# Pooling and spatial-gating mixer layer with SwiGLU feed-forward and DeepNorm

A Trainium2 kernel in raw Bass for eight cores, and a series of changes to it. Each change is traced through the code, then its result is given.

Each core handles 8192 tokens as 16 blocks of 512. A block is projected, pooled, gated, mixed and normalised, and then goes through the feed-forward, whose `ffn` slots also carry the next block's mixer work. Weights for the feed-forward stream through seven slots of `ring`, rows of x and h sit in the eight slots of `hr`, and matmul results rotate over eight PSUM banks. `Sched` records tasks per engine and derives most semaphore waits from declared buffer names: a read waits for the last writer on any engine, while a compute task that overwrites a buffer skips waits for earlier tasks of its own engine. Names listed under `excl` count as both read and written, so they always wait for the last writer.

## The reference

~~~python
import math
import jax, jax.numpy as jnp
from jax import lax
import numpy as np
D_MODEL = 1024
BATCH = 32
SEQ = 2048
DEPTH = 1
MIX_WIDTH = D_MODEL
POOL_WIDTH = MIX_WIDTH // 2
POOL_WINDOWS = (2, 4, 8, 16)
POOL_GROUPS = len(POOL_WINDOWS)
POOL_CH = POOL_WIDTH // POOL_GROUPS
SGU_WIDTH = MIX_WIDTH - POOL_WIDTH
SGU_HEADS = 4
SGU_HD = SGU_WIDTH // SGU_HEADS
CHUNK = 128
IN_COLS = POOL_WIDTH + 2 * SGU_WIDTH
D_FF = int(math.ceil((8 * D_MODEL / 3) / 256) * 256)
LN_EPS = 1e-5
DEEPNORM_ALPHA = float((2.0 * DEPTH) ** 0.25)
DEEPNORM_BETA = float((8.0 * DEPTH) ** -0.25)
kernel_name = "hybrid_pool_sgu_deepnorm_layer"
def layer_norm(x, g, b):
    xf = x.astype(jnp.float32)
    mu = jnp.mean(xf, axis=-1, keepdims=True)
    var = jnp.mean(jnp.square(xf - mu), axis=-1, keepdims=True)
    out = (xf - mu) * lax.rsqrt(var + LN_EPS)
    return (out * g.astype(jnp.float32) + b.astype(jnp.float32)).astype(x.dtype)
def causal_multiscale_pool(xp):
    S = xp.shape[1]
    xf = xp.astype(jnp.float32)
    cs0 = jnp.pad(jnp.cumsum(xf, axis=1), ((0, 0), (1, 0), (0, 0)))
    pos = jnp.arange(1, S + 1, dtype=jnp.int32)
    outs = []
    for g, w in enumerate(POOL_WINDOWS):
        sl = slice(g * POOL_CH, (g + 1) * POOL_CH)
        c = cs0[..., sl]
        lower = jnp.pad(c, ((0, 0), (w - 1, 0), (0, 0)))[:, :S]
        cnt = jnp.minimum(pos, w).astype(jnp.float32)[None, :, None]
        outs.append((c[:, 1:] - lower) / cnt - xf[..., sl])
    return jnp.stack(outs, axis=2)
def spatial_gating(z, ln_g, ln_b, w_s, b_s):
    B, S, _ = z.shape
    u, v = z[..., :SGU_WIDTH], z[..., SGU_WIDTH:]
    v = layer_norm(v, ln_g, ln_b)
    v = v.reshape(B, S // CHUNK, CHUNK, SGU_HEADS, SGU_HD)
    mask = jnp.tril(jnp.ones((CHUNK, CHUNK), dtype=w_s.dtype))
    ws = w_s * mask[None]
    mixed = jnp.einsum('hts,bnshd->bnthd', ws, v)
    mixed = mixed + jnp.transpose(b_s)[None, None, :, :, None]
    return u * mixed.reshape(B, S, SGU_WIDTH)
def swiglu_ffn(h, w_gate_up, w_down):
    gu = jnp.einsum('bsd,df->bsf', h, w_gate_up)
    gate, up = gu[..., :D_FF], gu[..., D_FF:]
    return jnp.einsum('bsf,fd->bsd', jax.nn.silu(gate) * up, w_down)
def setup_inputs(seed: int = 0) -> dict:
    key = jax.random.key(seed)
    ks = jax.random.split(key, 16)
    f32 = jnp.float32
    def nrm(k, shape, scale):
        return jax.random.normal(k, shape, f32) * scale
    return {
        "x": jax.random.normal(ks[0], (BATCH, SEQ, D_MODEL), f32),
        "w_in": nrm(ks[1], (DEPTH, D_MODEL, IN_COLS), D_MODEL ** -0.5),
        "pool_w": nrm(ks[2], (DEPTH, POOL_GROUPS, POOL_CH, POOL_CH), POOL_CH ** -0.5),
        "pool_scale": 1.0 + nrm(ks[3], (DEPTH, POOL_WIDTH), 0.1),
        "sgu_ln_g": 1.0 + nrm(ks[4], (DEPTH, SGU_WIDTH), 0.01),
        "sgu_ln_b": nrm(ks[5], (DEPTH, SGU_WIDTH), 0.01),
        "sgu_w": nrm(ks[6], (DEPTH, SGU_HEADS, CHUNK, CHUNK), CHUNK ** -0.5),
        "sgu_b": 1.0 + nrm(ks[7], (DEPTH, SGU_HEADS, CHUNK), 0.01),
        "w_out": nrm(ks[8], (DEPTH, MIX_WIDTH, D_MODEL), MIX_WIDTH ** -0.5 * DEEPNORM_BETA),
        "ln1_g": 1.0 + nrm(ks[9], (DEPTH, D_MODEL), 0.01),
        "ln1_b": nrm(ks[10], (DEPTH, D_MODEL), 0.01),
        "w_gate_up": nrm(ks[11], (DEPTH, D_MODEL, 2 * D_FF), D_MODEL ** -0.5),
        "w_down": nrm(ks[12], (DEPTH, D_FF, D_MODEL), D_FF ** -0.5 * DEEPNORM_BETA),
        "ln2_g": 1.0 + nrm(ks[13], (DEPTH, D_MODEL), 0.01),
        "ln2_b": nrm(ks[14], (DEPTH, D_MODEL), 0.01),
    }
def reference(x, w_in, pool_w, pool_scale, sgu_ln_g, sgu_ln_b, sgu_w, sgu_b,
              w_out, ln1_g, ln1_b, w_gate_up, w_down, ln2_g, ln2_b):
    B, S, _ = x.shape
    alpha = jnp.asarray(DEEPNORM_ALPHA, dtype=x.dtype)
    for l in range(DEPTH):
        proj = jnp.einsum('bsd,dc->bsc', x, w_in[l])
        xp = proj[..., :POOL_WIDTH]
        zg = jax.nn.gelu(proj[..., POOL_WIDTH:], approximate=False)
        pooled = causal_multiscale_pool(xp)
        pool_out = jnp.einsum('bsgc,gcd->bsgd', pooled, pool_w[l].astype(jnp.float32))
        pool_out = (pool_out.reshape(B, S, POOL_WIDTH) * pool_scale[l]).astype(x.dtype)
        sgu_out = spatial_gating(zg, sgu_ln_g[l], sgu_ln_b[l], sgu_w[l], sgu_b[l])
        mix = jnp.concatenate([pool_out, sgu_out], axis=-1)
        mix = jnp.einsum('bsc,cd->bsd', mix, w_out[l])
        h = layer_norm(alpha * x + mix, ln1_g[l], ln1_b[l])
        x = layer_norm(alpha * h + swiglu_ffn(h, w_gate_up[l], w_down[l]), ln2_g[l], ln2_b[l])
    return x
~~~

## The kernel

This version passes the check below.

~~~python
import numpy as np
from contextlib import ExitStack
import concourse.bass as bass
import concourse.mybir as mybir
from concourse.bass_utils import run_bass_kernel_spmd
F32 = mybir.dt.float32
BF16 = mybir.dt.bfloat16
AF = mybir.ActivationFunctionType
ALU = mybir.AluOpType
N_CORES = 8
D = 1024
SEQ = 2048
TOK = 4 * SEQ
NBLK = TOK // 128
NMT = NBLK // 4
DFF = 2816
NJ = DFF // 128
IN_COLS = 1536
ALPHA = float(2.0 ** 0.25)
EPS = 1e-5
WINDOWS = (2, 4, 8, 16)
H_RING = 8
DN_GROUPS = (4, 4, 4, 4, 4, 2)
class Sched:
    ENGS = ("pe", "act", "dve", "pool", "sp")
    def __init__(self, eng_sems, dma_sems):
        self.eng_sems = eng_sems
        self.dma_sems = dma_sems
        self.count = {e: 0 for e in self.ENGS}
        self.prog = {e: [] for e in self.ENGS}
        self.waited = {e: {} for e in self.ENGS}
        self.last_write = {}
        self.reads = {}
        self.dma_rr = {q: 0 for q in dma_sems}
        self.dma_cnt = {q: [0] * len(dma_sems[q]) for q in dma_sems}
    def _need(self, eng, tok, raw, strict):
        sem, val, prod, is_dma = tok
        if not strict and not is_dma and prod == eng and not raw:
            return None
        if self.waited[eng].get(id(sem), 0) >= val:
            return None
        return tok
    def _deps(self, eng, reads, writes, strict=False):
        toks = []
        for b in reads:
            t = self.last_write.get(b)
            if t is not None and self._need(eng, t, True, strict):
                toks.append(t)
        for b in writes:
            t = self.last_write.get(b)
            if t is not None and self._need(eng, t, False, strict):
                toks.append(t)
            for t in self.reads.get(b, ()):
                if self._need(eng, t, False, strict):
                    toks.append(t)
        best = {}
        for sem, val, prod, is_dma in toks:
            k = id(sem)
            if k not in best or best[k][1] < val:
                best[k] = (sem, val)
        return list(best.values())
    def _emit_waits(self, eng, waits):
        for sem, val in waits:
            self.waited[eng][id(sem)] = max(self.waited[eng].get(id(sem), 0), val)
            self.prog[eng].append(("wait", sem, val))
    def _commit(self, tok, reads, writes):
        for b in reads:
            self.reads.setdefault(b, []).append(tok)
        for b in writes:
            self.last_write[b] = tok
            self.reads[b] = []
    def task(self, eng, fn, reads=(), writes=(), excl=()):
        reads = list(reads) + list(excl)
        writes = list(writes) + list(excl)
        self._emit_waits(eng, self._deps(eng, reads, writes))
        self.count[eng] += 1
        tok = (self.eng_sems[eng], self.count[eng], eng, False)
        self.prog[eng].append(("op", fn, self.eng_sems[eng], 1))
        self._commit(tok, reads, writes)
        return tok
    def dma(self, q, out, in_, reads=(), writes=()):
        waits = self._deps(q, reads, writes, strict=True)
        i = self.dma_rr[q]
        self.dma_rr[q] = (i + 1) % len(self.dma_sems[q])
        sem = self.dma_sems[q][i]
        prev = self.dma_cnt[q][i]
        if prev > 0 and self.waited[q].get(id(sem), 0) < prev:
            waits.append((sem, prev))
        self._emit_waits(q, waits)
        self.dma_cnt[q][i] = prev + 16
        tok = (sem, prev + 16, None, True)
        def fn(e, out=out, in_=in_):
            return e.dma_start(out=out, in_=in_)
        self.prog[q].append(("op", fn, sem, 16))
        self._commit(tok, reads, writes)
        return tok
    def final_wait(self, eng, toks):
        best = {}
        for sem, val, prod, is_dma in toks:
            k = id(sem)
            if k not in best or best[k][1] < val:
                best[k] = (sem, val)
        self._emit_waits(eng, list(best.values()))
    def run(self, eng, handle):
        for item in self.prog[eng]:
            if item[0] == "wait":
                handle.wait_ge(item[1], item[2])
            else:
                item[1](handle).then_inc(item[2], item[3])
def build_nc():
    nc = bass.Bass("TRN2", target_bir_lowering=False)
    def din(name, shape):
        return nc.dram_tensor(name, list(shape), F32, kind="ExternalInput").ap()
    x_d = din("x", [TOK, D])
    xT_d = din("xT", [NMT, 128, 8, 512])
    wv_d = din("wv", [128, 8, 512])
    wu_d = din("wu", [128, 8, 512])
    wpT_d = din("wpT", [128, 4, 1024])
    poolw_d = din("pool_w", [128, 4, 128])
    scaleB_d = din("scaleB", [128, 512])
    sgT_d = din("sgu_gT", [128, 4])
    sbB_d = din("sgu_bB", [128, 512])
    swT_d = din("sgu_wT", [128, 4, 128])
    bsB_d = din("sgu_bsB", [128, 4, 128])
    wout_d = din("w_out", [128, 8, D])
    g1B_d = din("ln1_gB", [128, D])
    b1B_d = din("ln1_bB", [128, D])
    wgu_d = din("w_gate_up", [NJ, 128, 8, 256])
    wdn_d = din("w_down", [2, 128, NJ, 512])
    g2B_d = din("ln2_gB", [128, D])
    b2B_d = din("ln2_bB", [128, D])
    ident_d = din("c_ident", [128, 128])
    triu_d = din("c_triu", [128, 4, 128])
    icf_d = din("c_icfirst", [128, 4, 16])
    out_d = nc.dram_tensor("out", [TOK, D], F32, kind="ExternalOutput").ap()
    scr_gu = nc.dram_tensor("scr_gu", [NJ, 128, 8, 256], BF16, kind="Internal").ap()
    scr_dn = nc.dram_tensor("scr_dn", [2, 6, 128, 4, 512], BF16, kind="Internal").ap()
    with ExitStack() as es:
        def sb(name, shape, dt):
            return es.enter_context(nc.sbuf_tensor("sb_" + name, list(shape), dt))
        wv = sb("wv", [128, 8, 512], BF16)
        wu = sb("wu", [128, 8, 512], BF16)
        wp = sb("wp", [128, 8, 512], BF16)
        wout = sb("wout", [128, 8, D], BF16)
        g1B = sb("g1B", [128, D], F32)
        b1B = sb("b1B", [128, D], F32)
        g2B = sb("g2B", [128, D], F32)
        b2B = sb("b2B", [128, D], F32)
        wsT = sb("wsT", [128, 4, 128], BF16)
        sgT = sb("sgT", [128, 4], F32)
        bias = sb("bias", [128, 4, 128], F32)
        icf = sb("icf", [128, 4, 16], F32)
        ident = sb("ident", [128, 128], BF16)
        LR = 16
        lnst = sb("lnst", [128, LR, 16], F32)
        mhalf = sb("mhalf", [128, 1], F32)
        xT = sb("xT", [128, 8, 512], BF16)
        gvr = sb("gvr", [128, 2, 512], F32)
        vh = sb("vh", [128, 4, 512], BF16)
        xp = sb("xp", [128, 4, 528], F32)
        pA = sb("pA", [128, 528], F32)
        pB = sb("pB", [128, 528], F32)
        pC = sb("pC", [128, 16], F32)
        t1r = sb("t1r", [128, 2, 512], F32)
        gur = sb("gur", [128, 2, 512], F32)
        mixT = sb("mixT", [128, 8, 512], BF16)
        hr = sb("hr", [128, H_RING, D], F32)
        HB = 4
        hbr = sb("hbr", [128, HB, D], BF16)
        hT = sb("hT", [128, 8, 512], BF16)
        SIL = 2
        silr = sb("silr", [128, SIL, 512], F32)
        aT = sb("aT", [128, NJ, 512], BF16)
        RING = 7
        ring = sb("ring", [128, RING, 2048], BF16)
        ps = es.enter_context(nc.psum_tensor("ps", [128, 8, 512], F32))
        eng_sems = {e: es.enter_context(nc.semaphore("sem_" + e)) for e in Sched.ENGS}
        dma_sems = {q: [es.enter_context(nc.semaphore(f"dsem_{q}{i}")) for i in range(8)]
                    for q in ("sp", "pool")}
        S = Sched(eng_sems, dma_sems)
        from collections import deque
        free_banks = deque(range(8))
        def bank():
            b = free_banks.popleft()
            free_banks.append(b)
            return b
        def bank_hold():
            return free_banks.popleft()
        def bank_release(b):
            free_banks.append(b)
        def bn(b):
            return f"psb{b}"
        ln_ctr = [0]
        def ln_new():
            r = ln_ctr[0] % LR
            ln_ctr[0] += 1
            return r
        def ln_stats(r, c, src, name):
            S.task("dve", lambda v: v.bn_stats(out=lnst[:, r, 6 * c:6 * c + 6], in_=src),
                   reads=[name], writes=[f"lnst{r}_{c}"])
        def ln_fin(r, nch):
            S.task("dve", lambda v: v.bn_aggr(out=lnst[:, r, 12:14],
                                              in_=lnst[:, r, 0:6 * nch].rearrange("p (c s) -> p c s", s=6)),
                   reads=[f"lnst{r}_{c}" for c in range(nch)], writes=[f"lnmv{r}"])
            S.task("dve", lambda v: v.tensor_scalar(out=lnst[:, r, 14:15], in0=lnst[:, r, 13:14], scalar1=EPS,
                                                    scalar2=None, op0=ALU.add),
                   reads=[f"lnmv{r}"], writes=[f"lnve{r}"])
            S.task("pool", lambda g: g.tensor_tensor(out=lnst[:, r, 15:16], in0=lnst[:, r, 14:15], in1=mhalf[:],
                                                     op=ALU.pow),
                   reads=[f"lnve{r}", "mhalf"], writes=[f"lnrs{r}"])
        def ln_apply(r, src, gB_, bB_, name, gname, bname):
            S.task("dve", lambda v: v.scalar_tensor_tensor(out=src, in0=src, scalar=lnst[:, r, 12:13], in1=gB_,
                                                           op0=ALU.subtract, op1=ALU.mult),
                   reads=[name, f"lnmv{r}", gname], writes=[name])
            S.task("dve", lambda v: v.scalar_tensor_tensor(out=src, in0=src, scalar=lnst[:, r, 15:16], in1=bB_,
                                                           op0=ALU.mult, op1=ALU.add),
                   reads=[name, f"lnrs{r}", bname], writes=[name])
        def load_xT(mt, k0=0, k1=8):
            if mt < NMT:
                S.dma("pool", xT[:, k0:k1, :], xT_d[mt, :, k0:k1, :],
                      writes=[n_ for n_, lo in (("xTa", 0), ("xTb", 4)) if k0 <= lo < k1])
        def load_x(gb, after=()):
            if gb < NBLK:
                s = gb % H_RING
                S.dma("sp", hr[:, s, :], x_d[gb * 128:(gb + 1) * 128, :], reads=list(after), writes=[f"h{s}"])
        NG = len(DN_GROUPS)
        chunks = [(half, kg) for half in range(2) for kg in range(NG)]
        NS = NJ + len(chunks)
        issued = [0]
        slot_of = {}
        def ring_ap(i, s):
            if i < NJ:
                return ring[:, s, :], wgu_d[i].rearrange("p k c -> p (k c)"), scr_gu[i].rearrange("p k c -> p (k c)")
            half, kg = chunks[i - NJ]
            nk = DN_GROUPS[kg]
            return (ring[:, s, 0:512 * nk], wdn_d[half, :, 4 * kg:4 * kg + nk, :].rearrange("p k c -> p (k c)"),
                    scr_dn[half, kg, :, 0:nk, :].rearrange("p k c -> p (k c)"))
        def from_f32(mt, i):
            return mt == 0 or (mt == 1 and i % 2 == 0)
        def issue_to(n):
            while issued[0] < min(n, NMT * NS):
                mt, i = divmod(issued[0], NS)
                s = issued[0] % RING
                slot_of[mt, i] = s
                dst, src, kept = ring_ap(i, s)
                if from_f32(mt, i):
                    S.dma("pool", dst, src, writes=[f"ring{s}"])
                else:
                    S.dma("sp", dst, kept, reads=[f"scr{i}"], writes=[f"ring{s}"])
                issued[0] += 1
        def keep(mt, i):
            if (mt == 0 and i % 2) or (mt == 1 and i % 2 == 0):
                s = slot_of[mt, i]
                src, _, kept = ring_ap(i, s)
                S.dma("sp", kept, src, reads=[f"ring{s}"], writes=[f"scr{i}"])
        wpT_sb = aT[:, 0:8, :].rearrange("p a k -> p (a k)").rearrange("p (g k) -> p g k", g=4)
        def prologue():
            S.task("pool", lambda g: g.memset(mhalf[:], -0.5), writes=["mhalf"])
            for k0, wn in ((0, "wva"), (4, "wvb")):
                load_xT(0, k0, k0 + 4)
                S.dma("pool", wv[:, k0:k0 + 4, :], wv_d[:, k0:k0 + 4, :], writes=[wn])
            S.dma("pool", aT[:, 8, :].rearrange("p (g d) -> p g d", g=4), poolw_d, writes=["aT8"])
            S.dma("pool", wpT_sb, wpT_d, writes=[f"aT{i}" for i in range(8)])
            S.dma("pool", aT[:, 9, :], sbB_d, writes=["aT9"])
            S.dma("pool", wu[:], wu_d, writes=["wu"])
            S.dma("pool", wout[:], wout_d, writes=["wout"])
            S.dma("pool", ident[:], ident_d, writes=["ident"])
            S.dma("sp", t1r[:, 0, :].rearrange("p (h t) -> p h t", h=4), swT_d, writes=["t10"])
            S.dma("sp", t1r[:, 1, :].rearrange("p (h t) -> p h t", h=4), triu_d, writes=["t11"])
            S.dma("sp", gur[:, 1, :], scaleB_d, writes=["gu1"])
            S.dma("sp", gur[:, 0, :].rearrange("p (h t) -> p h t", h=4), bsB_d, writes=["gu0"])
            S.dma("sp", sgT[:], sgT_d, writes=["sgT"])
            S.dma("sp", icf[:], icf_d, writes=["icf"])
            for gb in range(4):
                load_x(gb, after=["wu"])
            S.dma("sp", g1B[:], g1B_d, writes=["g1B"])
            S.dma("sp", b1B[:], b1B_d, writes=["b1B"])
        def v_first():
            bks = [bank() for _ in range(4)]
            for half, (xn, wn) in enumerate((("xTa", "wva"), ("xTb", "wvb"))):
                for b in range(4):
                    def f(t, half=half, b=b):
                        for k in range(4 * half, 4 * half + 4):
                            ins = t.matmul(ps[:, bks[b], :], lhsT=xT[:, k, b * 128:(b + 1) * 128], rhs=wv[:, k, :],
                                           start=(k == 0), stop=(k == 7))
                        return ins
                    S.task("pe", f, reads=[xn, wn], writes=[bn(bks[b])] if half else (),
                           excl=() if half else [bn(bks[b])])
            return bks
        def fold_sgu():
            S.task("dve", lambda v: v.tensor_tensor(out=wsT[:].rearrange("p h t -> p (h t)"), in0=t1r[:, 0, :],
                                                    in1=t1r[:, 1, :], op=ALU.mult),
                   reads=["t10", "t11"], writes=["wsT"])
            b = bank()
            def f_b(t):
                for h in range(4):
                    ins = t.matmul(ps[:, b, h * 128:(h + 1) * 128], lhsT=aT[:, 9, h * 128:(h + 1) * 128],
                                   rhs=wsT[:, h, :], start=True, stop=True)
                return ins
            S.task("pe", f_b, reads=["aT9", "wsT"], excl=[bn(b)])
            S.task("dve", lambda v: v.tensor_tensor(out=bias[:].rearrange("p h t -> p (h t)"), in0=ps[:, b, :],
                                                    in1=gur[:, 0, :], op=ALU.add),
                   reads=["gu0"], excl=[bn(b)], writes=["bias"])
        def fold_pool():
            wpT = wpT_sb
            for kk in range(8):
                b = bank()
                def f_w(t, kk=kk, b=b):
                    for g in range(4):
                        ins = t.matmul(ps[:, b, g * 128:(g + 1) * 128], lhsT=wpT[:, g, kk * 128:(kk + 1) * 128],
                                       rhs=aT[:, 8, g * 128:(g + 1) * 128], start=True, stop=True)
                    return ins
                S.task("pe", f_w, reads=[f"aT{i}" for i in range(9)], excl=[bn(b)])
                S.task("dve", lambda v, kk=kk, b=b: v.tensor_tensor(out=wp[:, kk, :], in0=ps[:, b, :],
                                                                    in1=gur[:, 1, :], op=ALU.mult),
                       reads=["gu1"], excl=[bn(b)], writes=[f"wp{kk}"])
        ctx = {}
        psum_ctr = [0]
        def it_v(mt, b, bk0=None):
            c = ctx.setdefault(("v", mt, b), {})
            c["bk"] = bk0
            def pe():
                bk = c["bk"] = bank()
                def f(t):
                    for k in range(8):
                        ins = t.matmul(ps[:, bk, :], lhsT=xT[:, k, b * 128:(b + 1) * 128], rhs=wv[:, k, :],
                                       start=(k == 0), stop=(k == 7))
                    return ins
                S.task("pe", f, reads=["xTa", "xTb", "wva", "wvb"], excl=[bn(bk)])
            def post():
                bk, s2 = c["bk"], b % 2
                S.task("act", lambda a: a.activation(out=gvr[:, s2, :], in_=ps[:, bk, :], func=AF.Gelu),
                       excl=[bn(bk)], writes=[f"gv{s2}"])
                r = c["r"] = ln_new()
                ln_stats(r, 0, gvr[:, s2, :], f"gv{s2}")
                ln_fin(r, 1)
            return (pe if bk0 is None else None), post, 1
        def it_vn(mt, b):
            c = ctx.setdefault(("v", mt, b), {})
            def post():
                r, s2 = c["r"], b % 2
                S.task("dve", lambda v: v.tensor_scalar(out=vh[:, b, :], in0=gvr[:, s2, :], scalar1=lnst[:, r, 12:13],
                                                        scalar2=lnst[:, r, 15:16], op0=ALU.subtract, op1=ALU.mult),
                       reads=[f"gv{s2}", f"lnmv{r}", f"lnrs{r}"], writes=[f"vh{b}"])
            return None, post, 0
        def it_p(mt, g):
            c = {}
            first = (mt % 4 == 0)
            w = WINDOWS[g]
            xn = f"xp{g}"
            def pe():
                bk = c["bk"] = bank()
                def f(t):
                    for k in range(8):
                        ins = t.matmul(ps[:, bk, :], lhsT=wp[:, k, g * 128:(g + 1) * 128], rhs=xT[:, k, :],
                                       start=(k == 0), stop=(k == 7))
                    return ins
                S.task("pe", f, reads=["xTa", "xTb"] + [f"wp{k}" for k in range(8)], excl=[bn(bk)])
            def post():
                bk = c["bk"]
                if first:
                    S.task("pool", lambda e: e.memset(xp[:, g, 0:16], 0.0), writes=[xn])
                else:
                    S.task("act", lambda a: a.activation(out=xp[:, g, 0:16], in_=xp[:, g, 512:528], func=AF.Copy),
                           reads=[xn], writes=[xn])
                S.task("act", lambda a: a.activation(out=xp[:, g, 16:528], in_=ps[:, bk, :], func=AF.Copy),
                       reads=[xn], excl=[bn(bk)], writes=[xn])
                src, sn = xp[:, g, :], xn
                step, todo = 1, []
                while step < w:
                    todo.append(step)
                    step *= 2
                for i, st in enumerate(todo):
                    lo = 17 - w + sum(todo[:i + 1])
                    dst, dn = ((pA, "pA"), (pB, "pB"))[psum_ctr[0] % 2]
                    psum_ctr[0] += 1
                    S.task("dve", lambda v, src=src, dst=dst, lo=lo, st=st: v.tensor_tensor(
                        out=dst[:, lo:528], in0=src[:, lo:528], in1=src[:, lo - st:528 - st], op=ALU.add),
                        reads=[sn], writes=[dn])
                    src, sn = dst, dn
                S.task("dve", lambda v, src=src: v.scalar_tensor_tensor(
                    out=mixT[:, g, :], in0=src[:, 16:528], scalar=1.0 / w, in1=xp[:, g, 16:528],
                    op0=ALU.mult, op1=ALU.subtract), reads=[sn, xn], writes=[f"mix{g}"])
                if first:
                    S.task("dve", lambda v, src=src: v.tensor_tensor(out=pC[:], in0=src[:, 16:32],
                                                                     in1=icf[:, g, :], op=ALU.mult),
                           reads=[sn, "icf"], writes=["pC"])
                    S.task("dve", lambda v: v.tensor_tensor(out=mixT[:, g, 0:16], in0=pC[:], in1=xp[:, g, 16:32],
                                                            op=ALU.subtract),
                           reads=["pC", xn], writes=[f"mix{g}"])
            return pe, post, 1
        def it_s(mt, h):
            c = {}
            def pe():
                bk = c["bk"] = bank()
                def f(t):
                    for b in range(4):
                        ins = t.matmul(ps[:, bk, b * 128:(b + 1) * 128], lhsT=vh[:, b, h * 128:(h + 1) * 128],
                                       rhs=wsT[:, h, :], start=True, stop=True)
                    return ins
                S.task("pe", f, reads=["vh0", "vh1", "vh2", "vh3", "wsT"], excl=[bn(bk)])
            def post():
                bk, s2 = c["bk"], h % 2
                S.task("dve", lambda v: v.scalar_tensor_tensor(
                    out=t1r[:, s2, :].rearrange("p (b t) -> p b t", b=4),
                    in0=ps[:, bk, :].rearrange("p (b t) -> p b t", b=4), scalar=sgT[:, h:h + 1],
                    in1=bias[:, h, :].unsqueeze(1).to_broadcast([128, 4, 128]), op0=ALU.mult, op1=ALU.add),
                    reads=["sgT", "bias"], excl=[bn(bk)], writes=[f"t1{s2}"])
            return pe, post, 1
        def it_u(mt, h):
            c = {}
            def pe():
                bk = c["bk"] = bank()
                def f(t):
                    for k in range(8):
                        ins = t.matmul(ps[:, bk, :], lhsT=wu[:, k, h * 128:(h + 1) * 128], rhs=xT[:, k, :],
                                       start=(k == 0), stop=(k == 7))
                    return ins
                S.task("pe", f, reads=["xTa", "xTb", "wu"], excl=[bn(bk)])
            def post():
                bk, s2 = c["bk"], h % 2
                S.task("act", lambda a: a.activation(out=gur[:, s2, :], in_=ps[:, bk, :], func=AF.Gelu),
                       excl=[bn(bk)], writes=[f"gu{s2}"])
                S.task("dve", lambda v: v.tensor_tensor(out=mixT[:, 4 + h, :], in0=t1r[:, s2, :], in1=gur[:, s2, :],
                                                        op=ALU.mult),
                       reads=[f"t1{s2}", f"gu{s2}"], writes=[f"mix{4 + h}"])
                if h == 3:
                    load_xT(mt + 1)
            return pe, post, 1
        def it_o(mt, b):
            gb = mt * 4 + b
            hs = gb % H_RING
            c = ctx.setdefault(("o", gb), {})
            def pe():
                bks = c["bk"] = (bank(), bank())
                def f(t):
                    for k in range(8):
                        for n_, b_ in enumerate(bks):
                            ins = t.matmul(ps[:, b_, :], lhsT=mixT[:, k, b * 128:(b + 1) * 128],
                                           rhs=wout[:, k, n_ * 512:(n_ + 1) * 512], start=(k == 0), stop=(k == 7))
                    return ins
                S.task("pe", f, reads=[f"mix{k}" for k in range(8)] + ["wout"], excl=[bn(b_) for b_ in bks])
            def post():
                r = c["r"] = ln_new()
                for n_, b_ in enumerate(c["bk"]):
                    z = hr[:, hs, n_ * 512:(n_ + 1) * 512]
                    S.task("dve", lambda v, z=z, b_=b_: v.scalar_tensor_tensor(
                        out=z, in0=z, scalar=ALPHA, in1=ps[:, b_, :], op0=ALU.mult, op1=ALU.add),
                        reads=[f"h{hs}"], excl=[bn(b_)], writes=[f"h{hs}"])
                    ln_stats(r, n_, z, f"h{hs}")
                ln_fin(r, 2)
            return pe, post, 2
        def it_on(mt, b):
            gb = mt * 4 + b
            hs, hb = gb % H_RING, gb % HB
            c = ctx.setdefault(("o", gb), {})
            def post():
                ln_apply(c["r"], hr[:, hs, :], g1B[:], b1B[:], f"h{hs}", "g1B", "b1B")
                S.task("act", lambda a: a.activation(out=hbr[:, hb, :], in_=hr[:, hs, :], func=AF.Copy),
                       reads=[f"h{hs}"], writes=[f"hb{hb}"])
            return None, post, 0
        def it_t(mt, b):
            hb = (mt * 4 + b) % HB
            c = {}
            def pe():
                bk = c["bk"] = bank()
                pv = ps[:, bk, :].bitcast(BF16)
                def f(t):
                    for k in range(8):
                        ins = t.transpose(pv[:, k * 128:(k + 1) * 128], hbr[:, hb, k * 128:(k + 1) * 128], ident[:])
                    return ins
                S.task("pe", f, reads=[f"hb{hb}", "ident"], excl=[bn(bk)])
            def post():
                bk = c["bk"]
                S.task("act", lambda a: a.activation(
                    out=hT[:, :, b * 128:(b + 1) * 128],
                    in_=ps[:, bk, :].bitcast(BF16).rearrange("p (k t) -> p k t", k=8), func=AF.Copy),
                    excl=[bn(bk)], writes=[f"hT{b}"])
            return pe, post, 1
        sil_ctr = [0]
        out_toks = []
        def it_gu(j, s):
            c = {}
            def pe():
                bg, bu = bank(), bank()
                c["b"] = (bg, bu)
                def f_gu(t):
                    for k in range(8):
                        ins = t.matmul(ps[:, bg, :], lhsT=ring[:, s, 256 * k:256 * k + 128], rhs=hT[:, k, :],
                                       start=(k == 0), stop=(k == 7))
                    for k in range(8):
                        ins = t.matmul(ps[:, bu, :], lhsT=ring[:, s, 256 * k + 128:256 * k + 256], rhs=hT[:, k, :],
                                       start=(k == 0), stop=(k == 7))
                    return ins
                S.task("pe", f_gu, reads=[f"ring{s}", "hT0", "hT1", "hT2", "hT3"], excl=[bn(bg), bn(bu)])
            def post():
                bg, bu = c["b"]
                q = sil_ctr[0] % SIL
                sil_ctr[0] += 1
                S.task("act", lambda a: a.activation(out=silr[:, q, :], in_=ps[:, bg, :], func=AF.Tanh, scale=0.5),
                       excl=[bn(bg)], writes=[f"sil{q}"])
                S.task("dve", lambda v: v.scalar_tensor_tensor(out=silr[:, q, :], in0=silr[:, q, :], scalar=1.0,
                                                               in1=ps[:, bg, :], op0=ALU.add, op1=ALU.mult),
                       reads=[f"sil{q}"], excl=[bn(bg)], writes=[f"sil{q}"])
                S.task("dve", lambda v: v.scalar_tensor_tensor(out=aT[:, j, :], in0=silr[:, q, :], scalar=0.5,
                                                               in1=ps[:, bu, :], op0=ALU.mult, op1=ALU.mult),
                       reads=[f"sil{q}"], excl=[bn(bu)], writes=[f"aT{j}"])
            return pe, post, 2
        def it_ln2(mt, b, r):
            gb = mt * 4 + b
            hs = gb % H_RING
            def post():
                ln_apply(r, hr[:, hs, :], g2B[:], b2B[:], f"h{hs}", "g2B", "b2B")
                out_toks.append(S.dma("sp", out_d[gb * 128:(gb + 1) * 128, :], hr[:, hs, :], reads=[f"h{hs}"]))
            return None, post, 0
        def run_slot(parts):
            pending = []
            used = 0
            for pe, post, nb in parts:
                if pe is not None:
                    if used + nb > len(free_banks):
                        for p in pending:
                            p()
                        pending.clear()
                        used = 0
                    pe()
                    used += nb
                if post is not None:
                    pending.append(post)
            for p in pending:
                p()
        def plan(mt, ln2):
            fill = [[] for _ in range(NS)]
            for b, it in enumerate(ln2):
                fill[1 + 2 * b].append(it)
            m = mt + 1
            if m < NMT:
                if mt:
                    for b in range(4):
                        fill[b].append(it_v(m, b))
                        fill[b + 1].insert(0, it_vn(m, b))
                    for i, g in enumerate((3, 2, 1, 0)):
                        fill[4 + i].append(it_p(m, g))
                    for h in range(4):
                        fill[8 + h].append(it_s(m, h))
                        fill[8 + h].append(it_u(m, h))
                o0 = 13 if mt else 5
                for b in range(4):
                    fill[o0 - 4 + 2 * b].append((None, lambda gb=m * 4 + b: load_x(gb), 0))
                    fill[o0 + 2 * b].append(it_o(m, b))
                    fill[o0 + 1 + 2 * b].insert(0, it_on(m, b))
                for b, s in enumerate((1, 2, 3, 8)):
                    fill[NJ + s].append(it_t(m, b))
            return fill
        def ffn(mt, ln2):
            fill = plan(mt, ln2)
            for j in range(NJ):
                issue_to(mt * NS + j + RING - 1)
                run_slot(fill[j] + [it_gu(j, slot_of[mt, j])])
                keep(mt, j)
            bd = None
            rs = [ln_new() for _ in range(4)]
            for c, (half, kg) in enumerate(chunks):
                issue_to(mt * NS + NJ + c + RING - 1)
                if kg == 0:
                    bd = [bank_hold() for _ in range(4)]
                s = slot_of[mt, NJ + c]
                nk = DN_GROUPS[kg]
                def pe(s=s, kg=kg, bd=bd, nk=nk):
                    def f_dn(t):
                        for kk in range(nk):
                            k = 4 * kg + kk
                            for b in range(4):
                                ins = t.matmul(ps[:, bd[b], :], lhsT=aT[:, k, b * 128:(b + 1) * 128],
                                               rhs=ring[:, s, 512 * kk:512 * kk + 512], start=(k == 0), stop=(k == NJ - 1))
                        return ins
                    S.task("pe", f_dn, reads=[f"ring{s}"] + [f"aT{4 * kg + kk}" for kk in range(nk)],
                           excl=[bn(b_) for b_ in bd])
                post = None
                if kg == NG - 1:
                    def post(bd=bd, half=half):
                        for b in range(4):
                            hs = (mt * 4 + b) % H_RING
                            z = hr[:, hs, half * 512:(half + 1) * 512]
                            S.task("dve", lambda v, z=z, b_=bd[b]: v.scalar_tensor_tensor(
                                out=z, in0=z, scalar=ALPHA, in1=ps[:, b_, :], op0=ALU.mult, op1=ALU.add),
                                reads=[f"h{hs}"], excl=[bn(bd[b])], writes=[f"h{hs}"])
                            bank_release(bd[b])
                        for b in range(4):
                            hs = (mt * 4 + b) % H_RING
                            ln_stats(rs[b], half, hr[:, hs, half * 512:(half + 1) * 512], f"h{hs}")
                            if half == 1:
                                ln_fin(rs[b], 2)
                run_slot(fill[NJ + c] + [(pe, post, 0)])
                keep(mt, NJ + c)
            return [it_ln2(mt, b, rs[b]) for b in range(4)]
        prologue()
        bks = v_first()
        for b in range(4):
            run_slot([it_v(0, b, bks[b])])
            if b:
                run_slot([it_vn(0, b - 1)])
        run_slot([it_vn(0, 3)])
        fold_pool()
        fold_sgu()
        for g in (3, 2, 1, 0):
            run_slot([it_p(0, g)])
        for h in range(4):
            run_slot([it_s(0, h), it_u(0, h)])
        issue_to(RING)
        S.dma("sp", g2B[:], g2B_d, writes=["g2B"])
        S.dma("sp", b2B[:], b2B_d, writes=["b2B"])
        for b in range(4):
            run_slot([it_o(0, b)])
            if b:
                run_slot([it_on(0, b - 1)])
        run_slot([it_v(1, 0), it_on(0, 3)])
        run_slot([it_t(0, 0)])
        run_slot([it_v(1, 1), it_vn(1, 0)])
        run_slot([it_t(0, 1)])
        run_slot([it_v(1, 2), it_vn(1, 1)])
        run_slot([it_t(0, 2)])
        run_slot([it_v(1, 3), it_vn(1, 2)])
        run_slot([it_t(0, 3)])
        run_slot([it_vn(1, 3)])
        for g in (3, 2, 1, 0):
            run_slot([it_p(1, g)])
        for h in range(4):
            run_slot([it_s(1, h), it_u(1, h)])
        ln2 = []
        for mt in range(NMT):
            ln2 = ffn(mt, ln2)
        for it in ln2:
            run_slot([it])
        S.final_wait("sp", out_toks)
        with nc.Block() as block:
            @block.sync
            def _(e):
                S.run("sp", e)
            @block.scalar
            def _(e):
                S.run("act", e)
            @block.vector
            def _(e):
                S.run("dve", e)
            @block.gpsimd
            def _(e):
                S.run("pool", e)
            @block.tensor
            def _(e):
                S.run("pe", e)
    return nc
def _constants():
    c = {}
    c["c_ident"] = np.eye(128, dtype=np.float32)
    triu = (np.arange(128)[:, None] <= np.arange(128)[None, :]).astype(np.float32)
    c["c_triu"] = np.ascontiguousarray(np.broadcast_to(triu[:, None, :], (128, 4, 128)))
    icf = np.zeros((128, 4, 16), np.float32)
    for g, w in enumerate(WINDOWS):
        icf[:, g, :] = (1.0 / np.minimum(np.arange(16) + 1, w).astype(np.float32))[None, :]
    c["c_icfirst"] = icf
    return c
def _bcast(v, n=128):
    v = np.asarray(v, dtype=np.float32).reshape(1, -1)
    return np.ascontiguousarray(np.broadcast_to(v, (n, v.shape[1])))
_NC_CACHE = {}
def kernel(x, w_in, pool_w, pool_scale, sgu_ln_g, sgu_ln_b, sgu_w, sgu_b,
           w_out, ln1_g, ln1_b, w_gate_up, w_down, ln2_g, ln2_b):
    f = lambda a: np.ascontiguousarray(np.asarray(a, dtype=np.float32))
    x = f(x)
    B, Sq, Dm = x.shape
    assert (B, Sq, Dm) == (32, SEQ, D)
    wi = f(w_in)[0]
    def rows(a):
        return f(a.reshape(-1, 128, a.shape[1]).transpose(1, 0, 2))
    gu = f(w_gate_up)[0].reshape(8, 128, 2, NJ, 128)
    shared = {
        "wv": rows(wi[:, 1024:1536]), "wu": rows(wi[:, 512:1024]),
        "wpT": f(wi[:, 0:512].T.reshape(4, 128, D).transpose(1, 0, 2)),
        "pool_w": f(f(pool_w)[0].transpose(1, 0, 2)), "scaleB": _bcast(f(pool_scale)[0]),
        "sgu_gT": f(f(sgu_ln_g)[0].reshape(4, 128).T), "sgu_bB": _bcast(f(sgu_ln_b)[0]),
        "sgu_wT": f(f(sgu_w)[0].transpose(2, 0, 1)),
        "sgu_bsB": _bcast(f(sgu_b)[0]).reshape(128, 4, 128),
        "w_out": rows(f(w_out)[0]), "ln1_gB": _bcast(f(ln1_g)[0]), "ln1_bB": _bcast(f(ln1_b)[0]),
        "w_gate_up": f(gu.transpose(3, 1, 0, 2, 4).reshape(NJ, 128, 8, 256)),
        "w_down": f(f(w_down)[0].reshape(NJ, 128, 2, 512).transpose(2, 1, 0, 3)),
        "ln2_gB": _bcast(f(ln2_g)[0]), "ln2_bB": _bcast(f(ln2_b)[0]),
    }
    shared.update(_constants())
    xs = x.reshape(N_CORES, TOK, D)
    in_maps = []
    for c in range(N_CORES):
        xT = xs[c].reshape(NMT, 512, 8, 128).transpose(0, 3, 2, 1)
        in_maps.append(dict(shared, x=f(xs[c]), xT=f(xT)))
    if "nc" not in _NC_CACHE:
        _NC_CACHE["nc"] = build_nc()
    res = run_bass_kernel_spmd(_NC_CACHE["nc"], in_maps, core_ids=list(range(N_CORES)))
    out = np.stack([np.asarray(r["out"], dtype=np.float32) for r in res.results], axis=0)
    return out.reshape(B, Sq, Dm)
~~~

## The check

Each version is built for the chip and then run in the instruction-level simulator with its race detector on. The run must end, and the outputs must be finite and agree with the reference within bounds. A version can fail by a data race (a PSUM bank conflict among them), a semaphore race, a deadlock, NaN or inf, wrong values, a read of memory that it has not written, or a refusal by the build. The simulator fills memory that was never written with NaN and refuses most reads of bytes that still belong to an earlier tile.

## Change 1, to the kernel above

~~~diff
--- before.py
+++ after.py
@@ -334,7 +334,7 @@
                 r = c["r"] = ln_new()
                 ln_stats(r, 0, gvr[:, s2, :], f"gv{s2}")
                 ln_fin(r, 1)
-            return (pe if bk0 is None else None), post, 1
+            return pe, post, 1
         def it_vn(mt, b):
             c = ctx.setdefault(("v", mt, b), {})
             def post():
@@ -355,7 +355,7 @@
                         ins = t.matmul(ps[:, bk, :], lhsT=wp[:, k, g * 128:(g + 1) * 128], rhs=xT[:, k, :],
                                        start=(k == 0), stop=(k == 7))
                     return ins
-                S.task("pe", f, reads=["xTa", "xTb"] + [f"wp{k}" for k in range(8)], excl=[bn(bk)])
+                S.task("pe", f, reads=["xT"] + [f"wp{k}" for k in range(8)], excl=[bn(bk)])
             def post():
                 bk = c["bk"]
                 if first:
~~~

The change makes `it_v` always return its `pe` step, so the first block recomputes the products `v_first` made, and has `it_p` declare a read of `xT` in place of `xTa` and `xTb`. Two things are to be checked: whether `it_p`'s matmuls stay ordered after the DMA that fills `xT` and before `load_xT` refills it, and whether the bank in `c["bk"]` holds the complete product that the Gelu reads.

Nothing writes a buffer named `xT`, so `_deps` finds no token for `it_p`'s new read. Every `it_p(mt, g)` follows `it_v(mt, 0)` in the PE program, and the declared reads of `xTa` and `xTb` there put the waits for the fill at or before that task. `load_xT(mt + 1)` is emitted by `it_u(mt, 3)`, whose matmuls still read both names and come after the block's four `it_p` tasks. The DMA waits for that task's count. The Trainium skill's page "TensorE: Matmul & The Clock Gate" states that matmuls complete in program order, so `it_p`'s reads have ended too.

`v_first` takes banks 0 to 3, and the four recomputations take 4 to 7. Running `pe` replaces `bk0` through `bk = c["bk"] = bank()`. Its `f` covers all eight `k`, starting at 0, from the same `xT` and `wv`. The Gelu lists that bank under `excl` and waits for the task. Banks 0 to 3 go unread, and `fold_pool` opens them afresh with `start=True`. Both places hold.

Verdict: it passes the check.

Result: the version passed the check.

## Change 2, to the kernel above

~~~diff
--- before.py
+++ after.py
@@ -529,26 +529,28 @@
                     pending.append(post)
             for p in pending:
                 p()
+        NG = len(DN_GROUPS)
+        chunks = [(half, kg) for half in range(2) for kg in range(NG)]
+        NS = NJ + len(chunks)
+        pre_gu = {}
         def plan(mt, ln2):
             fill = [[] for _ in range(NS)]
             for b, it in enumerate(ln2):
                 fill[1 + 2 * b].append(it)
             m = mt + 1
             if m < NMT:
-                if mt:
-                    for b in range(4):
-                        fill[b].append(it_v(m, b))
-                        fill[b + 1].insert(0, it_vn(m, b))
-                    for i, g in enumerate((3, 2, 1, 0)):
-                        fill[4 + i].append(it_p(m, g))
-                    for h in range(4):
-                        fill[8 + h].append(it_s(m, h))
-                        fill[8 + h].append(it_u(m, h))
-                o0 = 13 if mt else 5
                 for b in range(4):
-                    fill[o0 - 4 + 2 * b].append((None, lambda gb=m * 4 + b: load_x(gb), 0))
-                    fill[o0 + 2 * b].append(it_o(m, b))
-                    fill[o0 + 1 + 2 * b].insert(0, it_on(m, b))
+                    fill[b].append(it_v(m, b))
+                    fill[b + 1].insert(0, it_vn(m, b))
+                for i, g in enumerate((3, 2, 1, 0)):
+                    fill[4 + i].append(it_p(m, g))
+                for h in range(4):
+                    fill[8 + h].append(it_s(m, h))
+                    fill[8 + h].append(it_u(m, h))
+                for b in range(4):
+                    fill[9 + 2 * b].append((None, lambda gb=m * 4 + b: load_x(gb), 0))
+                    fill[13 + 2 * b].append(it_o(m, b))
+                    fill[14 + 2 * b].insert(0, it_on(m, b))
                 for b, s in enumerate((1, 2, 3, 8)):
                     fill[NJ + s].append(it_t(m, b))
             return fill
~~~

The change drops the `mt == 0` case from `plan`, so the first `ffn` call also schedules the next block's `it_v`, `it_p`, `it_s` and `it_u`, and it repeats some definitions. Two things are to be checked: whether `xT` holds block 1 when `plan(0, ...)` runs these items, and whether `xp[:, g, 0:16]` receives the preceding block's last columns each time `it_p(1, g)` runs.

Before the loop over `ffn`, the code already runs `it_v(1, b)`, `it_p(1, g)`, `it_s(1, h)` and `it_u(1, h)`. The `post` of `it_u(1, 3)` meets `if h == 3:` and calls `load_xT(2)`. `plan(0, ...)` now lists the same items in slots 0 to 11. The matmuls of `it_v`, `it_p` and `it_u` read `xTa` and `xTb`, last written by that DMA, so they wait for block 2 and use it. The repeated items overwrite `vh` and all eight rows of `mixT`. In slots 13 to 19, `it_o(1, b)` then adds block 2's mix to block 1's rows of x.

The first `it_p(1, g)` copies block 0's tail into `xp[:, g, 0:16]`. The second copies block 1's tail and fills the rest with block 2. The repeated `it_u(1, 3)` loads block 2 again, so `it_p(2, g)` takes block 2's own tail as history.

The redefined `NG`, `chunks` and `NS` keep their values. Every access is still ordered, so the run ends, with wrong values throughout block 1 and at the head of block 2.

Verdict: it gives wrong values.

Result: the version gave wrong values.

~~~text
output 0 (32, 2048, 1024): relative error 1.376e-01 (under 2e-2 is asked for); farthest at (0, 890, 678): 0.42245301604270935 for -2.6592907905578613
~~~

## Change 3, to the kernel above

~~~diff
--- before.py
+++ after.py
@@ -574,8 +574,9 @@
                                 ins = t.matmul(ps[:, bd[b], :], lhsT=aT[:, k, b * 128:(b + 1) * 128],
                                                rhs=ring[:, s, 512 * kk:512 * kk + 512], start=(k == 0), stop=(k == NJ - 1))
                         return ins
+                    banks = [bn(b_) for b_ in bd]
                     S.task("pe", f_dn, reads=[f"ring{s}"] + [f"aT{4 * kg + kk}" for kk in range(nk)],
-                           excl=[bn(b_) for b_ in bd])
+                           writes=banks if kg else (), excl=() if kg else banks)
                 post = None
                 if kg == NG - 1:
                     def post(bd=bd, half=half):
~~~

The change declares the down-projection banks under `excl` only for the first `f_dn` task of each half and under `writes` for the later ones. Two things are to be checked: whether successive `f_dn` tasks accumulate in order into the banks of `bd` without a wait on the PE semaphore between them, and whether the vector engine's read of each bank in `post` still waits for the last `f_dn` task.

The first `f_dn` of a half has `kg` 0 and lists its four banks under `excl`, so it waits for each bank's previous user. The next five list them under `writes`; there `_need` sees `prod == eng and not raw` and returns `None`, so no PE wait is emitted. The banks came from `bank_hold`, which removes them from `free_banks`, so no filler task touches them. Only `k == 0` starts a sum, and `k` runs to 21 over the six tasks. The Trainium skill's page "PSUM — Partial Sum Buffer" states that matmuls start and complete in program order and that their PSUM writes land in issue order, so all 22 products accumulate.

Each `writes` entry still goes through `_commit`, which makes the sixth task the bank's `last_write`. In `post` the vector task has the bank under `excl`; its read is of a PE token, so it waits on `sem_pe`. `run` attaches that increment to the matmul `f_dn` returns, its last. `bank_release` follows, and the vector task becomes the writer that the next user waits for.

Verdict: it passes the check.

Result: the version passed the check.

## Change 4, to the kernel above

~~~diff
--- before.py
+++ after.py
@@ -315,7 +315,6 @@
                                                                     in1=gur[:, 1, :], op=ALU.mult),
                        reads=["gu1"], excl=[bn(b)], writes=[f"wp{kk}"])
         ctx = {}
-        psum_ctr = [0]
         def it_v(mt, b, bk0=None):
             c = ctx.setdefault(("v", mt, b), {})
             c["bk"] = bk0
@@ -372,8 +371,7 @@
                     step *= 2
                 for i, st in enumerate(todo):
                     lo = 17 - w + sum(todo[:i + 1])
-                    dst, dn = ((pA, "pA"), (pB, "pB"))[psum_ctr[0] % 2]
-                    psum_ctr[0] += 1
+                    dst, dn = ((pA, "pA"), (pB, "pB"))[i % 2]
                     S.task("dve", lambda v, src=src, dst=dst, lo=lo, st=st: v.tensor_tensor(
                         out=dst[:, lo:528], in0=src[:, lo:528], in1=src[:, lo - st:528 - st], op=ALU.add),
                         reads=[sn], writes=[dn])
~~~

The change removes `psum_ctr` and picks `pA` or `pB` in `it_p` from the step index `i`, so every group's first sum goes to `pA`. Two things are to be checked: whether a group's first write to `pA` lands only after the preceding group's last read of `pA`, and whether every step within a group writes a buffer other than the one it reads.

`it_p` runs groups 3, 2, 1, 0, whose windows 16, 8, 4, 2 take four, three, two and one sums. With `[i % 2]` group 2 sums into `pA`, `pB`, `pA`, and its `scalar_tensor_tensor` into `mixT` reads `pA`. Group 1's first sum then writes `pA`. The reader is on the same engine, so `_need` meets `prod == eng and not raw` and returns `None`. The remaining wait is for group 1's `xp`, filled by the activation engine from a PE bank; neither waits for group 2's `mixT` task.

In block 0 `first` is true, and the task that reads `pC` waits for one issued after that read of `pA`. In block 1 those two tasks are absent. The vector stream has waited for its own tasks only through group 2's third sum, so the new write is unordered against the read of `pA`.

Within a group the first step reads `xp` and each later one reads the buffer its predecessor wrote, so no step writes what it reads. The data race between groups 2 and 1 stands.

Verdict: it fails with a data race.

Result: the version failed with a data race.

~~~text
RaceCondition: Single-core race (core 0)
WRITE(sb_pA) without proper synchronization with prior op READ(sb_pA) which is DVE instruction #113, but this WRITE is only synchronized with DVE instructions through #112.
Prior Instruction I-3991 : DVE TensorScalarPtr out=[dt.bfloat16@sb_mixT_set+1024:[[4096, 128], [1, 512]]] in=[dt.float32@sb_pA_set+16:[[528, 128], [1, 512]], 0.125, dt.float32@sb_xp_set+1072:[[2112, 128], [1, 512]]] op0=AluOpType.mult reverse0=False op1=AluOpType.subtract reverse1=False apply_transpose=False is_tensor_scalar_addr=False is_scalar_tensor_tensor=True is_tensor_tensor_scan=False negate_second_output=False  update:S[sem_dve]++1
[cut]
~~~

## Change 5, to the kernel above

~~~diff
--- before.py
+++ after.py
@@ -154,6 +154,7 @@
         LR = 16
         lnst = sb("lnst", [128, LR, 16], F32)
         mhalf = sb("mhalf", [128, 1], F32)
+        lnz = sb("lnz", [128, 24], F32)
         xT = sb("xT", [128, 8, 512], BF16)
         gvr = sb("gvr", [128, 2, 512], F32)
         vh = sb("vh", [128, 4, 512], BF16)
@@ -560,7 +561,8 @@
                 keep(mt, j)
             bd = None
             rs = [ln_new() for _ in range(4)]
-            for c, (half, kg) in enumerate(chunks):
+            last = mt == NMT - 1
+            for c, (half, kg) in enumerate(chunks[:NG] if last else chunks):
                 issue_to(mt * NS + NJ + c + RING - 1)
                 if kg == 0:
                     bd = [bank_hold() for _ in range(4)]
@@ -591,9 +593,88 @@
                             ln_stats(rs[b], half, hr[:, hs, half * 512:(half + 1) * 512], f"h{hs}")
                             if half == 1:
                                 ln_fin(rs[b], 2)
+                        if last:
+                            hs = (mt * 4 + 3) % H_RING
+                            for q in range(2):
+                                S.task("dve", lambda v, q=q: v.bn_stats(out=lnz[:, 6 * q:6 * q + 6],
+                                                                        in_=hr[:, hs, q * 256:(q + 1) * 256]),
+                                       reads=[f"h{hs}"], writes=[f"lnz{q}"])
                 run_slot(fill[NJ + c] + [(pe, post, 0)])
                 keep(mt, NJ + c)
-            return [it_ln2(mt, b, rs[b]) for b in range(4)]
+            if not last:
+                return [it_ln2(mt, b, rs[b]) for b in range(4)]
+            ffn_end(mt, rs)
+            return []
+        def ffn_end(mt, rs):
+            issue_to(NMT * NS)
+            bks = [bank_hold() for _ in range(5)]
+            slots = [slot_of[mt, NJ + NG + kg] for kg in range(NG)]
+            def down(b, c0, c1, bk, kgs, first):
+                def f(t):
+                    for kg in kgs:
+                        for kk in range(DN_GROUPS[kg]):
+                            k = 4 * kg + kk
+                            ins = t.matmul(ps[:, bk, 0:c1 - c0], lhsT=aT[:, k, b * 128:(b + 1) * 128],
+                                           rhs=ring[:, slots[kg], 512 * kk + c0:512 * kk + c1],
+                                           start=(k == 0), stop=(k == NJ - 1))
+                    return ins
+                S.task("pe", f, reads=[f"ring{slots[kg]}" for kg in kgs] +
+                       [f"aT{4 * kg + kk}" for kg in kgs for kk in range(DN_GROUPS[kg])],
+                       writes=() if first else [bn(bk)], excl=[bn(bk)] if first else ())
+            def add(b, c0, c1, bk):
+                hs = (mt * 4 + b) % H_RING
+                z = hr[:, hs, 512 + c0:512 + c1]
+                S.task("dve", lambda v: v.scalar_tensor_tensor(
+                    out=z, in0=z, scalar=ALPHA, in1=ps[:, bk, 0:c1 - c0], op0=ALU.mult, op1=ALU.add),
+                    reads=[f"h{hs}"], excl=[bn(bk)], writes=[f"h{hs}"])
+                return z, f"h{hs}"
+            def center(r, src, name):
+                S.task("dve", lambda v: v.scalar_tensor_tensor(out=src, in0=src, scalar=lnst[:, r, 12:13], in1=g2B[:],
+                                                               op0=ALU.subtract, op1=ALU.mult),
+                       reads=[name, f"lnmv{r}", "g2B"], writes=[name])
+            def finish(r, gb, name, parts):
+                hs = gb % H_RING
+                for c0, c1 in parts:
+                    pn = f"{name}_{c0}"
+                    S.task("dve", lambda v, c0=c0, c1=c1: v.scalar_tensor_tensor(
+                        out=hr[:, hs, c0:c1], in0=hr[:, hs, c0:c1], scalar=lnst[:, r, 15:16], in1=b2B[:, c0:c1],
+                        op0=ALU.mult, op1=ALU.add), reads=[name, f"lnrs{r}", "b2B"], writes=[pn])
+                    out_toks.append(S.dma("sp", out_d[gb * 128:(gb + 1) * 128, c0:c1], hr[:, hs, c0:c1], reads=[pn]))
+            for b in range(4):
+                if b == 0:
+                    for kg in range(NG):
+                        down(b, 0, 512, bks[b], [kg], kg == 0)
+                elif b < 3:
+                    down(b, 0, 512, bks[b], range(NG), True)
+                else:
+                    down(b, 0, 256, bks[3], range(NG), True)
+                    down(b, 256, 512, bks[4], range(NG), True)
+            for b in range(3):
+                z, name = add(b, 0, 512, bks[b])
+                ln_stats(rs[b], 1, z, name)
+                ln_fin(rs[b], 2)
+                hs = (mt * 4 + b) % H_RING
+                center(rs[b], hr[:, hs, :], name)
+                if b == 2:
+                    break
+                finish(rs[b], mt * 4 + b, name, [(0, D)])
+            r, gb = rs[3], mt * 4 + 3
+            for q in range(2):
+                z3, name3 = add(3, 256 * q, 256 * q + 256, bks[3 + q])
+                S.task("dve", lambda v, q=q, z3=z3: v.bn_stats(out=lnz[:, 12 + 6 * q:18 + 6 * q], in_=z3),
+                       reads=[name3], writes=[f"lnz{2 + q}"])
+                if q == 0:
+                    finish(rs[2], mt * 4 + 2, name, [(0, D)])
+            S.task("dve", lambda v: v.bn_aggr(out=lnst[:, r, 12:14], in_=lnz[:].rearrange("p (c s) -> p c s", s=6)),
+                   reads=[f"lnz{q}" for q in range(4)], writes=[f"lnmv{r}"])
+            S.task("dve", lambda v: v.tensor_scalar(out=lnst[:, r, 14:15], in0=lnst[:, r, 13:14], scalar1=EPS,
+                                                    scalar2=None, op0=ALU.add),
+                   reads=[f"lnmv{r}"], writes=[f"lnve{r}"])
+            S.task("pool", lambda g: g.tensor_tensor(out=lnst[:, r, 15:16], in0=lnst[:, r, 14:15], in1=mhalf[:],
+                                                     op=ALU.pow),
+                   reads=[f"lnve{r}", "mhalf"], writes=[f"lnrs{r}"])
+            center(r, hr[:, gb % H_RING, :], name3)
+            finish(r, gb, name3, [(0, 512), (512, D)])
         prologue()
         bks = v_first()
         for b in range(4):
~~~

The change replaces the second half of the last block's down projection with `ffn_end`, which works per token block, splits the final one into two column parts, and gathers its statistics in `lnz`. Two things are to be checked: whether all six `ring` slots in `slots` hold their chunks until the last `down` task has read them, and whether `finish`'s part names order each output DMA after the final write to its columns of `hr`.

The second half's chunks are stream entries 538 to 543, so `slot_of` gives slots 6, 0, 1, 2, 3, 4, all different. The loop issues through entry 542, and `issue_to(NMT * NS)` adds 543. That load overwrites the slot of entry 536, the fifth chunk of the first half, whose `f_dn` is already recorded as a reader, so the DMA waits for it. `issue_to` stops at 544, so nothing refills a slot afterwards. Every `down` task lists its slots under `reads` and waits for their loads.

`finish` writes columns `c0:c1` and declares `pn`; its DMA reads `pn` and the same columns, so it waits for that write. For the final token block, `h7_0` and `h7_512` cover 0 to 511 and 512 to 1023. Each `finish` task reads `name`, last written by `center`. `center` itself follows `bn_aggr`, whose wait on `lnz3`, or in `ln_fin` on the second half's `lnst` entry for the other token blocks, covers all earlier `bn_stats` reads of that slot. No later `load_x` reuses these slots, so the separate names expose nothing.

Verdict: it passes the check.

Result: the version passed the check.
